# A change to a kernel

A Trainium2 kernel in raw Bass. Each change is traced through the code before it is run; then its result is given, and at the end why.

## The inputs

From the reference program:

~~~python
D_MODEL = 1024
BATCH = 1
SEQ = 256
DEPTH = 2
GRID_W = 64
CTX_LEN = 256
N_MIXERS = 4
DIFF_MIXER = 0
NA_MIXER = 1
GQA_MIXER = 2
CONV_MIXER = 3
HEAD_DIM = 64
ATTN_SCALE = HEAD_DIM ** -0.5
DIFF_HEADS = D_MODEL // (2 * HEAD_DIM)
NA_HEADS = D_MODEL // HEAD_DIM
NA_WR = 8
NA_WC = 16
NA_QC = 16
NA_KC = NA_QC + NA_WC
GQA_Q_HEADS = D_MODEL // HEAD_DIM
GQA_KV_HEADS = 4
GQA_GROUP = GQA_Q_HEADS // GQA_KV_HEADS
ROPE_THETA = 10000.0
Q_BLOCK = 128
CONV_WIDTH = 3
N_EXPERTS = 16
N_GROUPS = 4
GROUP_SIZE = N_EXPERTS // N_GROUPS
GROUP_SCORE_TOPK = 2
TOPK_GROUPS = 1
TOP_K = 2
EXPERT_FF = 512
NORM_EPS = 1e-6
NEG_INF = -1e30
kernel_name = 'hybrid_interleaved_diffusion_trunk_shared_router_moe'
_drawn_inputs = setup_inputs
def setup_inputs(seed: int = 0) -> dict:
    key = jax.random.key(seed)
    keys = iter(jax.random.split(key, 64))
    def nrm(shape, scale):
        return jax.random.normal(next(keys), shape, jnp.float32) * scale
    def gain(shape):
        return 1.0 + nrm(shape, 0.02)
    n_a, n_b, n_c, n_d = (len(range(m, DEPTH, N_MIXERS)) for m in range(N_MIXERS))
    d = D_MODEL
    fan = d ** -0.5
    return {
        'x': nrm((BATCH, SEQ, d), 1.0),
        'c': nrm((BATCH, d), 1.0),
        'ctx': nrm((BATCH, CTX_LEN, d), 1.0),
        'c_ctx': nrm((d,), 1.0),
        'ada_w': nrm((DEPTH, d, 6 * d), 0.5 * fan),
        'ada_b': nrm((DEPTH, 6 * d), 0.02),
        'norm1_g': gain((DEPTH, d)),
        'norm2_g': gain((DEPTH, d)),
        'final_norm_g': gain((d,)),
        'diff_w_qkv': nrm((n_a, d, 3 * d), fan),
        'diff_w_o': nrm((n_a, d, d), fan),
        'diff_lambda_q1': nrm((n_a, HEAD_DIM), 0.1),
        'diff_lambda_k1': nrm((n_a, HEAD_DIM), 0.1),
        'diff_lambda_q2': nrm((n_a, HEAD_DIM), 0.1),
        'diff_lambda_k2': nrm((n_a, HEAD_DIM), 0.1),
        'diff_subln_g': gain((n_a, 2 * HEAD_DIM)),
        'na_w_qkv': nrm((n_b, d, 3 * d), fan),
        'na_w_o': nrm((n_b, d, d), fan),
        'na_rpb': nrm((n_b, NA_HEADS, 2 * NA_WR - 1, 2 * NA_WC - 1), 0.1),
        'gqa_w_qkv': nrm((n_c, d, (GQA_Q_HEADS + 2 * GQA_KV_HEADS) * HEAD_DIM), fan),
        'gqa_w_o': nrm((n_c, GQA_Q_HEADS * HEAD_DIM, d), fan),
        'gqa_q_norm_g': gain((n_c, HEAD_DIM)),
        'gqa_k_norm_g': gain((n_c, HEAD_DIM)),
        'conv_w_in': nrm((n_d, d, 3 * d), fan),
        'conv_w': nrm((n_d, CONV_WIDTH, d), CONV_WIDTH ** -0.5),
        'conv_w_out': nrm((n_d, d, d), fan),
        'router_w': nrm((d, N_EXPERTS), fan),
        'router_bias': nrm((N_EXPERTS,), 0.01),
        'moe_w_gate': nrm((DEPTH, N_EXPERTS, d, EXPERT_FF), fan),
        'moe_w_up': nrm((DEPTH, N_EXPERTS, d, EXPERT_FF), fan),
        'moe_w_down': nrm((DEPTH, N_EXPERTS, EXPERT_FF, d), EXPERT_FF ** -0.5),
    }
def setup_inputs(seed=0):
    import zlib
    import numpy as np
    out = dict(_drawn_inputs(seed))
    spreads = {}
    factors = {'final_norm_g': 9.164, 'diff_subln_g': 3.757, 'na_rpb': 25.848}
    for name, (base, spread) in spreads.items():
        noise = np.random.default_rng([zlib.crc32(name.encode()), seed]).standard_normal(out[name].shape)
        drawn = base * np.exp(spread * noise) if base else spread * noise
        out[name] = jnp.asarray(drawn.astype(out[name].dtype))
    for name, factor in factors.items():
        out[name] = (out[name] * factor).astype(out[name].dtype)
    return out
~~~

## The kernel

This version passes the check below. Parts that the changes do not touch are left out, as marked.

~~~python
import math
from contextlib import ExitStack
import numpy as np
import concourse.bass as bass
from concourse import mybir
F32 = mybir.dt.float32
F32R = mybir.dt.float32r
I32 = mybir.dt.int32
ALU = mybir.AluOpType
ACT = mybir.ActivationFunctionType
X_AXIS = mybir.AxisListType.X
P = 128
D = 1024
KC = D // P
SEQ = 256
CTX = 256
LAYERS = 2
TILES = (SEQ + CTX) // P
CTX_TILES = CTX // P
GRID_W = 64
GRID_H = SEQ // GRID_W
HD = 64
SCALE = HD ** -0.5
EPS = 1e-6
DIFF_HEADS = D // (2 * HD)
NA_HEADS = D // HD
NA_WR, NA_WC = 8, 16
RPB_H, RPB_W = 2 * NA_WR - 1, 2 * NA_WC - 1
# ... lines 29 to 33 left out
STRIP = 512
NEG = 1e30
NO_ROW = 100000
SLOTS = 32
GROUPS = P // SLOTS
MAX_BLOCKS = N_EXP + (2 * (SEQ + CTX) - N_EXP) // SLOTS
BLK_COLS = MAX_BLOCKS + 3
# ... lines 41 to 43 left out
SET_KB = (0, 48, 96)
H_KB, R_KB, EXTRA_KB, ARENA_KB = 144, 160, 168, 184
EXTRA = 3
TILES_OF = [list(range(TILES)), list(range(CTX_TILES, TILES))]
# ... lines 48 to 57 left out
def constants():
    t = np.zeros((P, CONST_COLS), np.float32)
    def put(name, a):
        lo, hi = CONST_AT[name]
# ... lines 62 to 89 left out
def build_trunk(nc, x, c, ctx, c_ctx, ada_w, ada_b, norm1_g, norm2_g, final_norm_g, diff_w_qkv, diff_w_o,
# ... lines 91 to 93 left out
    with ExitStack() as stack:
        def sb(name, shape, dt=F32):
            return stack.enter_context(nc.sbuf_tensor(name, shape, dt))
        def sem(name):
            return stack.enter_context(nc.semaphore(name))
        def over(name, kb, shape, dt=F32):
            with ExitStack() as shared:
                if kb > 0:
                    shared.enter_context(nc.sbuf_tensor(f"below_{name}", [P, kb * 256], F32))
                return shared.enter_context(nc.sbuf_tensor(name, shape, dt))
        x_high = over("x_high", SET_KB[0], [P, KC, TILES * P], F32R)
        w_high = [over(f"w_high_{i}", SET_KB[0] + 16 + 8 * i, [P, KC // 2, STRIP], F32R) for i in range(3)]
        small_in = over("small_in", SET_KB[0] + 40, [P, D])
        mod_part = over("mod_part", SET_KB[0] + 46, [P, STRIP])
        tm_ctx = over("tm_ctx", SET_KB[0] + 40, [P, CTX_TILES, D])
        ada_late = over("ada_late", SET_KB[0], [P, 2, KC, STRIP])
        qT = over("qT", SET_KB[1], [P, KC, TILES * P])
        q_lat = over("q_lat", SET_KB[1], [P, KC, SEQ])
        tm_lat = over("tm_lat", SET_KB[1] + 8, [P, TILES - CTX_TILES, D])
        kT = over("kT", SET_KB[1] + 16, [P, KC, TILES * P])
        val = over("val", SET_KB[1] + 32, [P, TILES, D])
        ring = over("ring", SET_KB[2], [P, 3, KC, STRIP])
        w_low = over("w_low", SET_KB[2], [P, 3, KC, STRIP], F32R)
        ao = over("ao", SET_KB[2] + 32, [P, TILES, D])
# ... lines 118 to 123 stand in the diff
        expert_sets = over("expert_sets", 0, [P, 3, 3, KC * STRIP])
        extra = over("extra", EXTRA_KB, [P, 2, KC * STRIP])
        sb("arena", [P, 256 * ARENA_KB])
        resid = sb("resid", [P, TILES, D])
        cst = sb("cst", [P, CONST_COLS])
        vec = sb("vec", [P, N_VEC])
        adab = sb("adab", [P, LAYERS * 48])
# ... lines 131 to 136 left out
        subln = sb("subln", [P, 1])
        stat = sb("stat", [P, 4, 4 * DIFF_HEADS])
        att = sb("att", [P, 4, 8])
# ... lines 140 to 147 left out
        ps = stack.enter_context(nc.psum_tensor("ps", [P, 8, 512], F32))
        vec_rows = small_in[:, 0:P]
        adab_rows = small_in[:, P:2 * P]
        lam_in = small_in[:, 2 * P:2 * P + 4 * HD].rearrange("p (a b) -> p a b", b=HD)
        lam_products = small_in[:, 4 * P:4 * P + 2 * HD].rearrange("p (a b) -> p a b", b=HD)
# ... lines 153 to 156 left out
        def heads_out(l, t):
            return ao[:, t - TILES_OF[l][0]]
# ... lines 159 to 191 left out
        y_dram = [nc.dram_tensor(f"expert_rows_{l}", [2 * TILES * P, D], F32).ap() for l in range(LAYERS)]
        mod_dram = [nc.dram_tensor(f"mod_rows_{l}", [96, P], F32) for l in range(LAYERS)]
        def const(name, n=None):
            lo, hi = CONST_AT[name]
            return cst[:, lo:hi]
        ident = const("ident")
# ... lines 198 to 211 left out
        s_v = sem("vector_steps")
# ... lines 213 to 233 left out
        s_sc = [sem(f"scores_{l}") for l in range(LAYERS)]
        s_nm = [sem(f"maxima_{l}") for l in range(LAYERS)]
        s_ex = [sem(f"exps_{l}") for l in range(LAYERS)]
        s_pr = sem("diff_probs")
        s_pt = [sem(f"probs_turned_{l}") for l in range(LAYERS)]
        s_pc = [sem(f"probs_turned_copied_{l}") for l in range(LAYERS)]
        s_pv = [sem(f"attended_{l}") for l in range(LAYERS)]
        s_oe = [sem(f"attended_copied_{l}") for l in range(LAYERS)]
        s_on = sem("heads_normalised")
        s_hs = sem("head_squares")
# ... lines 244 to 249 stand in the diff
        s_hst = [sem(f"h2_stored_{l}") for l in range(LAYERS)]
        s_h2t = [sem(f"h2_turned_{l}") for l in range(LAYERS)]
        s_h2A = [sem(f"h2_turned_copied_act_{l}") for l in range(LAYERS)]
        s_lg = [sem(f"logits_{l}") for l in range(LAYERS)]
        s_lgs = sem("logits_scaled")
        s_le = [sem(f"logit_exps_{l}") for l in range(LAYERS)]
        s_ch = [sem(f"choices_{l}") for l in range(LAYERS)]
# ... lines 257 to 289 left out
        qkv_jobs, strips, at = [], [], []
# ... lines 291 to 330 left out
        def strip(l, j):
            return STRIP_AT[strips[l][j][4]]
# ... lines 333 to 348 left out
        def split_weights(eng, l, p, half):
# ... lines 350 to 354 left out
            if eng is nc.scalar:
# ... lines 356 to 361 left out
                eng.copy(high, strip(l, st)[:, ks]).then_inc(s_whi, 1)
# ... lines 363 to 366 left out
        def split_inputs(eng, l, s, half):
            ks, cols = slice(half * KC // 2, (half + 1) * KC // 2), slice(s * CTX, s * CTX + (CTX, SEQ)[s])
            number = sum(HALF_INPUTS[:l]) + 2 * s + half
            if eng is nc.scalar:
                for copied in (s_heA, s_heD):
                    eng.wait_ge(copied[l], s * KC // 2 + (half + 1) * KC // 4)
                eng.copy(x_high[:, ks, cols], hT[:, ks, cols]).then_inc(s_xhi, 1)
# ... lines 374 to 377 left out
        STREAM_BANKS = [(0, 1, 2, 3), (2, 3, 6, 7)]
        def stream_in(eng, l, s):
            for half in range(2):
                j = 2 * half + (eng is nc.vector)
                eng.wait_ge(s_ht[l][s], j + 1)
                for c in range(2):
                    k = 2 * j + c
                    src = ps[:, STREAM_BANKS[s][j], c * 2 * P:(c + 1) * 2 * P]
                    dst = hT[:, k, s * 2 * P:(s + 1) * 2 * P]
                    shift, scale = mod[:, l, k, s:s + 1], mod[:, l, KC + k, s:s + 1]
                    if eng is nc.scalar:
                        eng.activation(dst, src, ACT.Identity, bias=shift, scale=scale).then_inc(s_heA[l], 1)
                    else:
                        eng.tensor_scalar(dst, src, scale, shift, ALU.mult, ALU.add).then_inc(s_heD[l], 1)
                split_inputs(eng, l, s, half)
        qkv_copy, qk_index = [], []
        for l in range(LAYERS):
            n_act = n_dve = n_qk = 0
            copies, index = [], []
            for g, t in qkv_jobs[l]:
                if l == 0 and g < 4 and t >= CTX_TILES:
                    n_dve += 1
                    copies.append(("dve", s_qeD[l], n_dve))
                else:
                    n_act += 1
                    copies.append(("act", s_qeA[l], n_act))
                index.append(n_qk if g < 4 else None)
                n_qk += g < 4
            qkv_copy.append(copies)
# ... lines 407 to 413 stand in the diff
            return CTX_TILES if t < CTX_TILES else TILES
        NT = [len(t) for t in TILES_OF]
        HALF = D // 2
        def scaled(l, m):
            return sum(NT[:l]) + m + 1
        N_KEPT = [4, 2]
        def gate_set(p):
            return p if p < EXTRA else "extra" if p == EXTRA else (p - 1) % 3
        def nth_load(w, p):
            used = [q for q in range(N_EXP) if (q % 3 if w == 2 else gate_set(q)) == (p % 3 if w == 2 else gate_set(p))]
            return used.index(p) + 1, len(used)
# ... lines 425 to 428 left out
        def _(sp):
            def small(dst, src):
                sp.dma_start(dst, src).then_inc(s_small, 16)
# ... lines 432 to 438 left out
            def load_strip(l, j):
                src, g, _, _, slot = strips[l][j]
                last = before_in_slot(l, slot, j)
                if last is not None:
                    _, _, used, value, _ = strips[l][last]
                    sp.wait_ge(used, value)
# ... lines 445 to 448 left out
            sp.dma_start(resid[:, 0:CTX_TILES], ctx.rearrange("a (t p) d -> p (a t) d", p=P)).then_inc(s_x, 16)
            sp.dma_start(resid[:, CTX_TILES:TILES], x.rearrange("a (t p) d -> p (a t) d", p=P)).then_inc(s_x, 16)
            for j in range(2, ADA_QKV + 1):
                load_strip(0, j)
            for i, v in enumerate((diff_lambda_q1, diff_lambda_k1, diff_lambda_q2, diff_lambda_k2)):
                sp.dma_start(lam_in[:, i, :], v.broadcast_to([P, HD])).then_inc(s_late, 16)
            sp.dma_start(rbias[:], router_bias.partition_broadcast(P)).then_inc(s_late, 16)
            sp.dma_start(rw[:], router_w.rearrange("(k p) e -> p k e", p=P)).then_inc(s_late, 16)
            def load_rows(l, targets):
                for i, piece, s in targets:
                    src = bass.AP(mod_dram[l], (piece * KC * 2 + s) * P, [[0, P], [2 * P, KC], [1, P]])
                    sp.dma_start(rows[:, i].rearrange("p (k n) -> p k n", n=P), src).then_inc(s_rows, 16)
# ... lines 461 to 484 left out
            def later_parts(l, p, which, ws, back=3):
                e = expert_at(l, p)
                for w in ws:
                    if w != 1:
                        blocks = sp.value_load(plan[0:1, bass.ds(p + 1 - (3 if w == 2 else back), 1)], min_val=1, max_val=MAX_BLOCKS)
                        sp.wait_ge((m_gu, m_gu, m_dn)[w][l], blocks + (w == 2))
# ... lines 491 to 497 stand in the diff
                    sp.wait_ge(used[l], value)
                    expert_weights(l, w, 2, 2)
                if l == 0:
                    sp.wait_ge(s_we[0], 2 * NT[0])
                    load_rows(0, [(s, 5, s) for s in range(2)])
                sp.wait_ge(s_h[l], NT[l])
                extra_part(l, 0)
                sp.wait_ge(s_hst[l], 16 * NT[l])
                sp.wait_ge(s_lg[l], NT[l] + 1)
# ... lines 507 to 518 left out
            def load_expert_rows(l, pairs):
# ... lines 520 to 522 left out
                for m, t in enumerate(TILES_OF[l]):
                    if m >= 2:
                        sp.wait_ge(s_cb[l], m - 1)
                    for k in range(2):
                        src = y_dram[l][k * TILES * P + m * P:k * TILES * P + (m + 1) * P, :]
                        sp.dma_start(val[:, 2 * (m % 2) + k], src).then_inc(s_yl[l][m % 2], 16)
            for w, used, value in ((0, s_ada, 2 * ADA - 1), (1, s_ada, 2 * ADA), (2, s_adt, 2 * ADA)):
                sp.wait_ge(used, value)
# ... lines 531 to 541 left out
            sp.wait_ge(s_cb[0], NT[0])
            for par in range(2):
                for h in range(NA_HEADS):
                    src = bass.AP(na_rpb.tensor, h * RPB_H * RPB_W + (NA_WR - 1 - 2 - par) * RPB_W + NA_WC - GRID_W,
                                  [[1, GRID_W], [RPB_W, 6], [1, GRID_W]])
                    sp.dma_start(bias[par * GRID_W:(par + 1) * GRID_W, h], src).then_inc(s_bias, 16)
# ... lines 548 to 555 left out
            sp.wait_ge(s_nm[1], len(units[1]))
# ... lines 557 to 560 left out
            for m, t in enumerate(TILES_OF[1]):
                sp.wait_ge(s_fin, m + 1)
                sp.dma_start(out[0, m * P:(m + 1) * P, :], heads_out(1, t)).then_inc(s_out, 16)
            sp.wait_ge(s_out, 16 * NT[1])
        @block.gpsimd
        def _(pool):
# ... lines 567 to 569 left out
            def fill(dst, value):
                fills[0] += 1
                pool.memset(dst, value).then_inc(s_set, 1)
                pool.wait_ge(s_set, fills[0])
            fill(cond[:], 0.0)
            for l in range(LAYERS):
                pool.wait_ge(s_lg[l], NT[l] + 1)
# ... lines 577 to 590 left out
                pool.wait_ge(s_hst[l], 16 * NT[l])
# ... lines 592 to 638 left out
                if l == 0:
                    pool.wait_ge(s_small, 16 * VECTOR_LOADS)
                    pool.wait_ge(s_bias, 16 * 2 * NA_HEADS)
                    valid = const("valid").unsqueeze(1).to_broadcast([P, 6, GRID_W])
                    invalid = const("invalid").unsqueeze(1).to_broadcast([P, 6, GRID_W])
                    for h in range(NA_HEADS):
                        pool.tensor_tensor(bias[:, h], bias[:, h], valid, ALU.mult).then_inc(s_bias_done, 1)
                    for h in range(NA_HEADS):
                        pool.wait_ge(s_bias_done, NA_HEADS)
                        pool.tensor_tensor(bias[:, h], bias[:, h], invalid, ALU.add).then_inc(s_bias_done, 1)
        @block.scalar
        def _(act):
            def square_rows(t, src, dst):
                act.activation(dst, src, ACT.Square, accum_out=stat[:, 0, t:t + 1]).then_inc(s_sq, 1)
# ... lines 653 to 656 left out
            def copy_mod(a):
# ... lines 658 to 660 left out
                act.copy(mod_part[:], ps[:, mod_banks(a)[0]]).then_inc(s_adc, 1)
# ... lines 662 to 665 left out
            def weigh_first(l, m):
                act.wait_ge(s_yl[l][m % 2], 32 * (m // 2 + 1))
                y1 = val[:, 2 * (m % 2)]
                act.activation(y1, y1, ACT.Copy, scale=wts[:, 0, m:m + 1]).then_inc(s_w1[l], 1)
# ... lines 670 to 676 left out
            for l in range(LAYERS):
# ... lines 678 to 681 left out
                if l == 0:
# ... lines 683 to 685 left out
                    act.activation(lam[:, 2:4], lam[:, 0:2], ACT.Exp).then_inc(s_lam_exp, 1)
# ... lines 687 to 692 left out
                def copy_turned(m, g, t):
                    act.wait_ge(s_qt[l], m + 1)
                    src = ps[:, 4 + m % 2].rearrange("p (k t) -> p k t", t=P)
                    kk = slice(4 * (g % 2), 4 * (g % 2) + 4)
                    if g >= 2:
                        act.copy(kT[:, kk, t * P:(t + 1) * P], src).then_inc(s_qc[l], 1)
                        return
                    q_to, t0 = (qT, t) if l == 0 else (q_lat, t - CTX_TILES)
                    act.copy(q_to[:, kk, t0 * P:(t0 + 1) * P], src).then_inc(s_qc[l], 1)
                last = None
                for n, (g, t) in enumerate(qkv_jobs[l]):
# ... lines 704 to 710 left out
                    if qkv_copy[l][n][0] == "act":
                        m = qk_index[l][n]
                        act.wait_ge(s_qm[l], n + 1)
                        if m is None:
                            dst = val[:, t, (g - 4) * STRIP:(g - 3) * STRIP]
                        else:
                            if m >= 2:
                                act.wait_ge(s_qt[l], m - 1)
                            dst = tm(l, 0)[:, (m % 2) * STRIP:(m % 2 + 1) * STRIP]
                        act.activation(dst, ps[:, n % 2], ACT.Copy,
                                       scale=SCALE if g < 2 else 1.0).then_inc(s_qeA[l], 1)
# ... lines 722 to 728 left out
                if l == 0:
                    def exps(u):
                        t, h = units[0][u]
                        nk = key_tiles(t) * P
                        act.wait_ge(s_nm[0], u + 1)
                        if u >= 3:
                            act.wait_ge(s_pt[0], u - 2)
                        for cc in range(2):
                            act.activation(hT[:, 2 * (u % 3) + cc, 0:nk], ps[:, 2 * (u % 2) + cc, 0:nk], ACT.Exp,
                                           bias=att[:, u % 3, cc:cc + 1],
                                           accum_out=att[:, u % 3, 4 + cc:5 + cc]).then_inc(s_ex[0], 1)
                    def copy_probs(u):
                        t, h = units[0][u]
                        nk = key_tiles(t) * P
                        act.wait_ge(s_pt[0], u + 1)
                        if u >= 2:
                            act.wait_ge(s_pv[0], u - 1)
                        act.copy(hT[:, 6 + u % 2, 0:nk], ps[:, (4, 7)[u % 2], 0:nk]).then_inc(s_pc[0], 1)
                    def copy_out(u):
                        t, h = units[0][u]
                        act.wait_ge(s_pv[0], u + 1)
                        act.activation(ps[:, 5, 2 * HD:4 * HD], ps[:, 5, 0:2 * HD], ACT.Square,
                                       accum_out=stat[:, 0, 8 * t + h:8 * t + h + 1]).then_inc(s_hs, 1)
                        act.copy(heads_out(0, t)[:, h * 2 * HD:(h + 1) * 2 * HD], ps[:, 5, 0:2 * HD]).then_inc(s_oe[0], 1)
                    U = len(units[0])
                    for u in range(U + 3):
                        if u < U:
                            exps(u)
                        if u % ATT_STEP == 0 and u // ATT_STEP < 2 * ADA - ADA_ATT:
                            copy_mod(ADA_ATT + u // ATT_STEP)
                        if 2 <= u < U + 2:
                            copy_probs(u - 2)
                        if u >= 3:
                            copy_out(u - 3)
                    act.wait_ge(s_ms, norm_step("sub"))
# ... lines 764 to 784 stand in the diff
                        act.wait_ge(s_lam, 3)
                    for hf in range(2):
# ... lines 787 to 796 stand in the diff
                    if hf == 1:
                        act.wait_ge(s_sq, squares(f"2 of {l}") + 2 * m)
                    act.activation(ps[:, 7], resid[:, t, hf * HALF:(hf + 1) * HALF], ACT.Square,
                                   accum_out=stat[:, 0, 8 * hf + t:8 * hf + t + 1]).then_inc(s_sq, 1)
                def copy_turned_row(m, hf):
                    act.wait_ge(s_h2t[l], 2 * m + hf + 1)
                    if l == 0 and m == NT[0] - 1 and hf == 0:
                        act.wait_ge(s_hst[0], 16 * (NT[0] - 2))
                    act.copy(turned_row(l, m)[:, 4 * hf:4 * hf + 4],
                             ps[:, 2 + hf].rearrange("p (k t) -> p k t", t=P)).then_inc(s_h2A[l], 1)
                def finish_row(m):
                    t = TILES_OF[l][m]
                    square_half(m, 1)
                    copy_turned_row(m, 1)
                    act.wait_ge(s_ms, norm_step(f"2 of {l}") + m)
                    act.activation(stat[:, 2, t:t + 1], stat[:, 1, t:t + 1], ACT.Sqrt).then_inc(s_rt, 1)
# ... lines 813 to 821 stand in the diff
                    square_half(m, 0)
                    copy_turned_row(m, 0)
                    if m >= 1:
                        store_h(m - 1)
                finish_row(NT[l] - 1)
                act.wait_ge(s_lgs, scaled(l, NT[l] - 1))
                act.activation(rt[:, 0, 0:NT[l] * N_EXP], logit_rows[:, 0:NT[l] * N_EXP], ACT.Exp, scale=-1.0).then_inc(s_le[l], 1)
                store_h(NT[l] - 1)
                def keep(m):
                    act.copy(kept(l, m), resid[:, TILES_OF[l][m]]).then_inc(s_keep, 1)
# ... lines 832 to 834 left out
                for m in range(2, NT[l]):
                    keep(m)
                pairs = act.value_load(plan[0:1, N_EXP + 1:N_EXP + 2], min_val=N_EXP // 2, max_val=(MAX_BLOCKS + 1) // 2)
                def copy_block_out(b):
                    act.copy(blk_out[b], ps[:, 5, 0:DG]).then_inc(m_y[l], 1)
                gate = ps[:, 0, 0:FG]
                with act.Fori(0, pairs) as j:
                    act.activation(att[:, 0, 3:4], att[:, 0, 0:1], ACT.Silu)
# ... lines 843 to 863 left out
            for m, t in enumerate(TILES_OF[1]):
                act.wait_ge(s_cb[1], m + 1)
                act.activation(heads_out(1, t), resid[:, t], ACT.Square, accum_out=stat[:, 0, t:t + 1]).then_inc(s_sq, 1)
# ... lines 867 to 869 left out
        def _(dve):
            steps = [0]
            def step(ins):
                steps[0] += 1
                ins.then_inc(s_v, 1)
                dve.wait_ge(s_v, steps[0])
# ... lines 876 to 879 left out
            tt, ts, stt = dve.tensor_tensor, dve.tensor_scalar, dve.scalar_tensor_tensor
# ... lines 881 to 891 left out
            def modulation(l, first, last):
                cols = slice(first * KC, last * KC)
# ... lines 894 to 906 left out
            def norm1(l, t):
# ... lines 908 to 911 left out
                ts(tm(l, t), resid[:, t], stat[:, 3, t:t + 1], None, ALU.mult).then_inc(s_xn[l], 1)
# ... lines 913 to 921 left out
            def router_weights(l):
                dve.wait_ge(s_ada, 2 * ADA)
                for s in range(l, 2):
                    shift, scale = (mod[:, l, piece * KC:(piece + 1) * KC, s].unsqueeze(2).to_broadcast([P, KC, N_EXP]) for piece in (3, 4))
# ... lines 926 to 929 left out
            for l in range(LAYERS):
# ... lines 931 to 955 left out
                for n, (g, t) in enumerate(qkv_jobs[l]):
# ... lines 957 to 973 left out
                    lo = CONST_AT["cos"][0] + 32 * (t - CTX_TILES)
                    cos = cst[:, lo:lo + 32].unsqueeze(1).to_broadcast([P, 16, 32])
                    lo = CONST_AT["sin"][0] + 32 * (t - CTX_TILES)
                    sin = cst[:, lo:lo + 32].unsqueeze(1).to_broadcast([P, 16, 32])
                    src = ps[:, n % 2].rearrange("p (a b) -> p a b", b=32)
                    by_cos = tm(l, 1)[:, 0:STRIP].rearrange("p (a b) -> p a b", b=32)
                    by_sin = tm(l, 1)[:, STRIP:2 * STRIP].rearrange("p (a b) -> p a b", b=32)
                    scale = SCALE if g < 2 else 1.0
# ... lines 982 to 985 left out
                    dst = tm(l, 0)[:, (m % 2) * STRIP:(m % 2 + 1) * STRIP].rearrange("p (a b) -> p a b", b=32)
                    step(tt(dst[:, 0::2], by_cos[:, 0::2], by_sin[:, 1::2], ALU.subtract))
                    sync(tt(dst[:, 1::2], by_cos[:, 1::2], by_sin[:, 0::2], ALU.add), s_qeD[l])
                if l == 0:
                    sum_mod(ADA_ATT - 1)
                    def maxima(u):
                        t, h = units[0][u]
                        nk = key_tiles(t) * P
                        dve.wait_ge(s_sc[0], u + 1)
                        if u >= 3:
                            dve.wait_ge(s_ex[0], 2 * (u - 2))
                        dve.tensor_reduce(att[:, u % 3, 0:2], ps[:, 2 * (u % 2):2 * (u % 2) + 2, 0:nk], X_AXIS, ALU.max,
                                          negate=True).then_inc(s_nm[0], 1)
                    def probs(u):
# ... lines 1000 to 1002 left out
                        dve.wait_ge(s_ex[0], 2 * u + 2)
                        step(dve.reciprocal(a[:, 6:8], a[:, 4:6]))
                        p0, p1 = hT[:, 2 * (u % 3), 0:nk], hT[:, 2 * (u % 3) + 1, 0:nk]
                        step(ts(p1, p1, a[:, 7:8], lam[:, 5:6], ALU.mult, ALU.mult))
                        stt(p0, p0, a[:, 6:7], p1, ALU.mult, ALU.add).then_inc(s_pr, 1)
                    U = len(units[0])
                    for u in range(U + 1):
                        if u < U:
# ... lines 1011 to 1019 left out
                        if u == U - 4:
                            router_weights(0)
                    dve.wait_ge(s_hs, U)
                    dve.wait_ge(s_oe[0], U)
                    sync(mean_square(stat[:, 1], stat[:, 0], 2 * HD), s_ms)
                    dve.wait_ge(s_rt, norm_step("sub"))
                    step(dve.reciprocal(stat[:, 3], stat[:, 2]))
                    def normalise_heads(m):
                        o = heads_out(0, m).rearrange("p (h d) -> p h d", d=2 * HD)
                        r = stat[:, 3, 8 * m:8 * m + 8].unsqueeze(2).to_broadcast([P, DIFF_HEADS, 2 * HD])
                        tt(o, o, r, ALU.mult).then_inc(s_on, 1)
# ... lines 1031 to 1056 stand in the diff
                if l == 0:
                    dve.wait_ge(s_rows, 16 * 6)
                else:
                    dve.wait_ge(s_rows, 16 * (8 + 4))
                def add_out(m, hf):
                    t = TILES_OF[l][m]
                    j = 2 * m + hf
                    cols = slice(hf * HALF, (hf + 1) * HALF)
                    dve.wait_ge(s_wm[l], j + 1)
                    step(tt(ps[:, j % 2], ps[:, j % 2], row(l, 0, t)[:, cols], ALU.mult))
                    sync(tt(resid[:, t, cols], resid[:, t, cols], ps[:, j % 2], ALU.add), s_we[l])
                    step(tt(heads_out(l, t)[:, cols], resid[:, t, cols], row(l, 2, t)[:, cols], ALU.mult))
                def finish_row(m):
                    t = TILES_OF[l][m]
# ... lines 1071 to 1075 left out
                    step(dve.reciprocal(stat[:, 3, t:t + 1], stat[:, 2, t:t + 1]))
                    stt(heads_out(l, t), heads_out(l, t), stat[:, 3, t:t + 1], row(l, 1, t), ALU.mult, ALU.add).then_inc(s_h[l], 1)
                    dve.wait_ge(s_lg[l], m + 2)
                    cols = slice(m * N_EXP, (m + 1) * N_EXP)
                    stt(logit_rows[:, cols], ps[:, 6, cols], stat[:, 3, t:t + 1], logit_shift[:, int(t >= CTX_TILES)],
# ... lines 1081 to 1168 left out
                tt(oh_slot[:, 0:Q], slot, rt[:, 13, 0:Q].unsqueeze(2).to_broadcast([P, Q, SLOTS]), ALU.is_equal).then_inc(s_oh[l], 1)
# ... lines 1170 to 1173 left out
                tt(here, here, dest.unsqueeze(3).to_broadcast([P, 2, nt, BLK_COLS]), ALU.mult).then_inc(s_oh[l], 1)
# ... lines 1175 to 1237 left out
        def _(pe):
            def turn(dst, src, rows_n=P):
                return pe.transpose(dst, src, ident[0:rows_n, 0:rows_n])
# ... lines 1241 to 1265 left out
            def modulation_rows(l):
                pe.wait_ge(s_mod, l + 2)
                turn(ps[0:96, 6, 0:P], mod[:, l].rearrange("p j s -> p (j s)")).then_inc(s_modT, 1)
# ... lines 1269 to 1271 left out
            for l in range(LAYERS):
                def turn_stream(s):
                    pe.wait_ge(s_xn[l], CTX_TILES * (s + 1))
# ... lines 1275 to 1279 left out
                    for j, bank in enumerate(STREAM_BANKS[s]):
                        for c in range(2):
                            for t in range(2):
                                mm = turn(ps[:, bank, (2 * c + t) * P:(2 * c + t + 1) * P],
                                          tm(l, 2 * s + t)[:, (2 * j + c) * P:(2 * j + c + 1) * P])
                        mm.then_inc(s_ht[l][s], 1)
                def turn_qk(n):
                    m = qk_index[l][n]
                    _, copied, value = qkv_copy[l][n]
                    pe.wait_ge(copied, value)
# ... lines 1290 to 1292 left out
                    for k in range(4):
                        mm = (turn_mirrored if mirrored else turn)(ps[:, 4 + m % 2, k * P:(k + 1) * P],
                                  tm(l, 0)[:, (m % 2) * STRIP + k * P:(m % 2) * STRIP + (k + 1) * P])
                    mm.then_inc(s_qt[l], 1)
                for n, (g, t) in enumerate(qkv_jobs[l]):
# ... lines 1298 to 1305 left out
                    if n >= 2:
                        kind, copied, value = qkv_copy[l][n - 2]
                        pe.wait_ge(copied, value)
                    pos, job, is_last = qkv_pos[l][n]
                    half_strip = HALF_STRIPS * l + 2 * pos
                    for k in range(KC):
                        half = k // (KC // 2)
                        if k % (KC // 2) == 0:
                            if pos == 0:
                                pe.wait_ge(s_xlo, sum(HALF_INPUTS[:l]) + 2 * (t // CTX_TILES) + half + 1)
# ... lines 1316 to 1320 left out
                        for i, (x_part, w_part) in enumerate(((x_high, high), (x_high, low), (x_low, high))):
                            mm = pe.matmul(ps[:, n % 2], x_part[:, k, tok], w_part, start=(k == 0 and i == 0),
                                           stop=(k == KC - 1 and i == 2))
                        if k == KC // 2 - 1 and is_last:
                            mm.then_inc(s_half, 1)
                    mm.then_inc(s_qm[l], 1)
# ... lines 1327 to 1342 left out
                for _, copied, value in qkv_copy[l][-2:]:
                    pe.wait_ge(copied, value)
                if l == 0:
                    def scores(u):
                        t, h = units[0][u]
                        nk = key_tiles(t) * P
                        if u >= 2:
                            pe.wait_ge(s_ex[0], 2 * (u - 1))
                        for cc in range(2):
                            dims = slice(cc * HD, (cc + 1) * HD)
                            mm = pe.matmul(ps[:, 2 * (u % 2) + cc, 0:nk], qT[dims, h, t * P:(t + 1) * P],
                                           kT[dims, h, 0:nk], start=True, stop=True)
                        mm.then_inc(s_sc[0], 1)
                    def turn_probs(u):
                        t, h = units[0][u]
                        pe.wait_ge(s_pr, u + 1)
                        if u >= 2:
                            pe.wait_ge(s_pc[0], u - 1)
                        for k in range(key_tiles(t)):
                            mm = turn(ps[:, (4, 7)[u % 2], k * P:(k + 1) * P], hT[:, 2 * (u % 3), k * P:(k + 1) * P])
                        mm.then_inc(s_pt[0], 1)
                    def attend(u):
                        t, h = units[0][u]
                        nk = key_tiles(t)
                        pe.wait_ge(s_pc[0], u + 1)
                        if u >= 1:
                            pe.wait_ge(s_oe[0], u)
                        for k in range(nk):
                            mm = pe.matmul(ps[:, 5, 0:2 * HD], hT[:, 6 + u % 2, k * P:(k + 1) * P],
                                           val[:, k, h * 2 * HD:(h + 1) * 2 * HD], start=(k == 0), stop=(k == nk - 1))
                        mm.then_inc(s_pv[0], 1)
                    U = len(units[0])
                    for u in range(U + 3):
                        if u < U:
# ... lines 1377 to 1379 left out
                        if 2 <= u < U + 2:
# ... lines 1381 to 1388 left out
                else:
                    def scores1(pair):
                        if pair >= 4:
                            pe.wait_ge(s_ex[1], pair - 2)
                        for u in (pair, pair + 1):
                            t, h = units[1][u]
                            dims = slice(h % 2 * HD, (h % 2 + 1) * HD)
                            pe.matmul(ps[:, u % 4], q_lat[dims, h // 2, (t - CTX_TILES) * P:(t - CTX_TILES + 1) * P], kT[dims, h // 2, :],
                                      start=True, stop=True).then_inc(s_sc[1], 1)
                    def turn_probs1(u):
                        pe.wait_ge(s_ex[1], u + 1)
# ... lines 1400 to 1436 stand in the diff
                    for hf in range(2):
                        j = 2 * m + hf
                        if j >= 2:
                            pe.wait_ge(s_we[l], j - 1)
# ... lines 1441 to 1449 stand in the diff
                            if hf == 0 and m >= 1 and k == 1:
                                turn_row(m - 1, 1)
                            if hf == 0 and m >= 1 and k == KC - 2:
                                logits(m - 1, 1)
                            if hf == 1 and k == KC // 2:
                                turn_row(m, 0)
                def turn_row(m, hf):
                    t = TILES_OF[l][m]
                    pe.wait_ge(s_we[l], 2 * m + hf + 1)
                    if m >= 1:
                        pe.wait_ge(s_h2A[l], 2 * (m - 1) + hf + 1)
                    for k in range(4):
                        mm = turn(ps[:, 2 + hf, k * P:(k + 1) * P], resid[:, t, (4 * hf + k) * P:(4 * hf + k + 1) * P])
                    mm.then_inc(s_h2t[l], 1)
                def logits(m, hf):
                    t = TILES_OF[l][m]
                    pe.wait_ge(s_h2A[l], 2 * m + hf + 1)
                    for k in range(4 * hf, 4 * hf + 4):
                        mm = pe.matmul(ps[:, 6, m * N_EXP:(m + 1) * N_EXP], turned_row(l, m)[:, k, :],
# ... lines 1469 to 1475 stand in the diff
                pe.wait_ge(s_mod, 4 + l)
                one = const("block")[:, 1:2].to_broadcast([P, P])
                for s in range(l, 2):
# ... lines 1479 to 1492 stand in the diff
                both = rt[:, 10:12, :].rearrange("p i w -> p (i w)")
                pe.matmul(ps[:, 4, 0:w + N_EXP], const("before"), both[:, 0:w + N_EXP], start=True, stop=False)
                for j in range(nt):
                    later = both[:, j * N_EXP:(j + 1) * N_EXP].unsqueeze(1).to_broadcast([P, nt - j, N_EXP])
                    mm = pe.matmul(ps[:, 4, (j + 1) * N_EXP:w + N_EXP].rearrange("p (a b) -> p a b", b=N_EXP), ones, later,
                                   start=False, stop=(j == nt - 1))
                mm.then_inc(s_rk[l], 1)
                pe.wait_ge(s_oh[l], 2)
                for q in range(2 * nt):
                    for g in range(GROUPS):
                        mm = pe.matmul(ps[g * SLOTS:(g + 1) * SLOTS, 4, P:P + BLK_COLS], oh_slot[:, q], oh_blk[:, q],
                                       start=(q == 0), stop=(q == 2 * nt - 1), skip_group_check=True)
                mm.then_inc(s_tab[l], 1)
                def block_products(bank, n_out, lhs_T, n_chunks, weights):
                    for k in range(n_chunks):
                        for g in range(GROUPS):
                            mm = pe.matmul(ps[g * SLOTS:(g + 1) * SLOTS, bank, 0:n_out], lhs_T[:, k, :], weights(k, g),
                                           start=(k == 0), stop=(k == n_chunks - 1), skip_group_check=True)
                    return mm
# ... lines 1512 to 1587 left out
~~~

## The check

Each version is built for the chip and then run in the instruction-level simulator with its race detector on. The run must end, and the outputs must be finite and agree with the reference within bounds. A version can fail by a data race, a semaphore race, a deadlock, NaN or inf, wrong values, a read of memory that it has not written, or a refusal by the build. The simulator fills memory that was never written with NaN and refuses most reads of bytes that still belong to an earlier tile.

## Change 1, to the kernel above

~~~diff
--- before.py
+++ after.py
@@ -118,6 +118,9 @@
         hT = over("hT", H_KB, [P, KC, TILES * P])
         x_low = over("x_low", H_KB, [P, KC, TILES * P], F32R)
         moe = over("moe", H_KB, [P, KC * TILES * P])
+        o_lat = over("o_lat", H_KB, [P, KC, SEQ])
+        prob = over("prob", H_KB + 8, [P, 4, TILES * P])
+        prob_T = over("prob_T", SET_KB[2] + 32, [P, 2, 2, TILES, SEQ])
         tm_all = over("tm_all", R_KB, [P, TILES, D])
         rows = over("rows", R_KB, [P, 6, D])
         bias = over("bias", R_KB, [P, NA_HEADS, 6, GRID_W])
@@ -244,6 +247,7 @@
         s_w1 = [sem(f"first_experts_weighed_{l}") for l in range(LAYERS)]
         s_ot = [sem(f"o_turned_{l}") for l in range(LAYERS)]
         s_oc = [sem(f"o_turned_copied_{l}") for l in range(LAYERS)]
+        s_rc = sem("sums_inverted")
         s_wm = [sem(f"wo_products_{l}") for l in range(LAYERS)]
         s_we = [sem(f"wo_added_{l}") for l in range(LAYERS)]
         s_h = [sem(f"h2_ready_{l}") for l in range(LAYERS)]
@@ -407,7 +411,12 @@
             qk_index.append(index)
         N_QK = [sum(i is not None for i in qk_index[l]) for l in range(LAYERS)]
         units = [[(t, h) for t in TILES_OF[0] for h in range(DIFF_HEADS)],
-                 [(t, h) for t in TILES_OF[1] for h in range(NA_HEADS)]]
+                 [(t, 2 * g + c) for g in range(NA_HEADS // 2) for t in TILES_OF[1] for c in range(2)]]
+        HEAD_PAIRS = NA_HEADS // 2
+        def row_sums(u):
+            return att[:, u % 4:u % 4 + 2, 4 * (u // 4 % 2) + 2:4 * (u // 4 % 2) + 3]
+        def inverse_sums(u, n=1):
+            return att[:, u % 4:u % 4 + n, 4 * (u // 4 % 2) + 3:4 * (u // 4 % 2) + 4]
         def mod_banks(a):
             return (6, 7) if a < ADA_ATT else (6, 6)
         def key_tiles(t):
@@ -491,7 +500,7 @@
                         sp.sem_inc(s_turn_sp, 1)
                     expert_weights(l, w, e, which[w == 2])
             def load_experts(l):
-                for w, used, value in ((0, s_sc, len(units[l])), (1, s_sc, len(units[l])), (2, s_pv, len(units[l]))):
+                for w, used, value in ((0, s_sc, len(units[l])), (1, s_sc, len(units[l])), (2, s_pv, (len(units[0]), HEAD_PAIRS)[l])):
                     sp.wait_ge(used[l], value)
                     expert_weights(l, w, 1, 1)
                 for w, used, value in ((0, s_wm, 2 * NT[l] - 1), (1, s_wm, 2 * NT[l])):
@@ -764,21 +773,23 @@
                     act.activation(stat[:, 2], stat[:, 1], ACT.Sqrt).then_inc(s_rt, 1)
                 else:
                     def copy_probs1(u):
+                        t, h = units[1][u]
                         act.wait_ge(s_pt[1], u + 1)
-                        if u >= 2:
-                            act.wait_ge(s_pv[1], u - 1)
-                        act.copy(hT[:, 4 + u % 2], ps[:, (4, 7)[u % 2]]).then_inc(s_pc[1], 1)
+                        if u >= 8:
+                            act.wait_ge(s_pv[1], u // 4 - 1)
+                        cols = slice((t - CTX_TILES) * P, (t - CTX_TILES + 1) * P)
+                        act.copy(prob_T[:, u // 4 % 2, h % 2, :, cols],
+                                 ps[:, (4, 7)[u % 2]].rearrange("p (k q) -> p k q", q=P)).then_inc(s_pc[1], 1)
                     U = len(units[1])
-                    for u, (t, h) in enumerate(units[1]):
-                        act.wait_ge(s_nm[1], u + 1)
-                        if u >= 4:
-                            act.wait_ge(s_pt[1], u - 3)
-                        act.activation(hT[:, u % 4], ps[:, u % 4], ACT.Exp, bias=att[:, u % 4, 0:1],
-                                       accum_out=att[:, u % 4, 2:3]).then_inc(s_ex[1], 1)
+                    for u in range(U + 2):
+                        if u < U:
+                            act.wait_ge(s_nm[1], u + 1)
+                            if u >= 4:
+                                act.wait_ge(s_pt[1], u - 3)
+                            act.activation(prob[:, u % 4], ps[:, u % 4], ACT.Exp, bias=att[:, u % 4, 4 * (u // 4 % 2):4 * (u // 4 % 2) + 1],
+                                           accum_out=att[:, u % 4, 4 * (u // 4 % 2) + 2:4 * (u // 4 % 2) + 3]).then_inc(s_ex[1], 1)
                         if u >= 2:
                             copy_probs1(u - 2)
-                    copy_probs1(U - 2)
-                    copy_probs1(U - 1)
                 def turned_out(m):
                     t = TILES_OF[l][m]
                     if l == 0 and m == 0:
@@ -787,10 +798,7 @@
                         act.wait_ge(s_ot[l], 2 * m + hf + 1)
                         dst = hT[:, 4 * hf:4 * hf + 4, t * P:(t + 1) * P]
                         src = ps[:, 4 + hf].rearrange("p (k t) -> p k t", t=P)
-                        if l == 0:
-                            act.activation(dst, src, ACT.Copy, scale=subln[:, 0:1]).then_inc(s_oc[l], 1)
-                        else:
-                            act.copy(dst, src).then_inc(s_oc[l], 1)
+                        act.activation(dst, src, ACT.Copy, scale=subln[:, 0:1]).then_inc(s_oc[l], 1)
                 def square_half(m, hf):
                     t = TILES_OF[l][m]
                     act.wait_ge(s_we[l], 2 * m + hf + 1)
@@ -813,9 +821,10 @@
                 def store_h(m):
                     act.wait_ge(s_h[l], m + 1)
                     act.dma_start(h_dram[l][m * P:(m + 1) * P, :], heads_out(l, TILES_OF[l][m])).then_inc(s_hst[l], 16)
-                turned_out(0)
+                if l == 0:
+                    turned_out(0)
                 for m in range(NT[l]):
-                    if m + 1 < NT[l]:
+                    if l == 0 and m + 1 < NT[l]:
                         turned_out(m + 1)
                     if m >= 1:
                         finish_row(m - 1)
@@ -1031,26 +1040,31 @@
                     normalise_heads(0)
                 else:
                     dve.wait_ge(s_bias_done, 2 * NA_HEADS)
-                    def scale_out(u):
-                        t, h = units[1][u]
-                        dve.wait_ge(s_ex[1], u + 1)
-                        step(dve.reciprocal(att[:, u % 4, 3:4], att[:, u % 4, 2:3]))
-                        dve.wait_ge(s_pv[1], u + 1)
-                        ts(heads_out(1, t)[:, h * HD:(h + 1) * HD], ps[:, 5 + u % 2, 0:HD], att[:, u % 4, 3:4], None,
-                           ALU.mult).then_inc(s_oe[1], 1)
-                    for u, (t, h) in enumerate(units[1]):
-                        a = att[:, u % 4]
-                        lo = 2 - 2 * (t - CTX_TILES)
-                        dve.wait_ge(s_sc[1], u + 1)
-                        loc = ps[:, u % 4, CTX:CTX + SEQ]
-                        step(tt(loc, loc, bias[:, h, lo:lo + GRID_H].rearrange("p r c -> p (r c)"), ALU.add))
-                        dve.tensor_reduce(a[:, 0:1], ps[:, u % 4], X_AXIS, ALU.max, negate=True).then_inc(s_nm[1], 1)
-                        if u >= 3:
-                            scale_out(u - 3)
+                    def invert_sums(u):
+                        dve.wait_ge(s_ex[1], u + 2)
+                        dve.reciprocal(inverse_sums(u, 2), row_sums(u)).then_inc(s_rc, 1)
+                    def scale_out(g):
+                        dve.wait_ge(s_pv[1], g + 1)
+                        in_order = o_lat[:, g].rearrange("p (b q) -> p b q", q=GRID_W)[:, :, ::-1]
+                        o, r = (ps[:, 5 + g % 2, i * SEQ:(i + 1) * SEQ].rearrange("p (b q) -> p b q", q=GRID_W) for i in range(2))
+                        step(dve.tensor_copy(in_order, r))
+                        tt(in_order, o, in_order, ALU.mult).then_inc(s_oe[1], 1)
+                    U = len(units[1])
+                    for u in range(U + 8):
+                        if u < U:
+                            t, h = units[1][u]
+                            lo = 2 - 2 * (t - CTX_TILES)
+                            dve.wait_ge(s_sc[1], u + 1)
+                            loc = ps[:, u % 4, CTX:CTX + SEQ]
+                            step(tt(loc, loc, bias[:, h, lo:lo + GRID_H].rearrange("p r c -> p (r c)"), ALU.add))
+                            dve.tensor_reduce(att[:, u % 4, 4 * (u // 4 % 2):4 * (u // 4 % 2) + 1], ps[:, u % 4], X_AXIS, ALU.max,
+                                              negate=True).then_inc(s_nm[1], 1)
+                        if u % 2 == 1 and 3 <= u < U + 3:
+                            invert_sums(u - 3)
+                        if u % 4 == 0 and u >= 8:
+                            scale_out(u // 4 - 2)
                         if u == 8:
                             router_weights(1)
-                    for u in range(len(units[1]) - 3, len(units[1])):
-                        scale_out(u)
                 if l == 0:
                     for m in range(1, TILES):
                         normalise_heads(m)
@@ -1400,37 +1414,40 @@
                         if u >= 2:
                             pe.wait_ge(s_pc[1], u - 1)
                         for k in range(TILES):
-                            mm = turn(ps[:, (4, 7)[u % 2], k * P:(k + 1) * P], hT[:, u % 4, k * P:(k + 1) * P])
+                            mm = turn(ps[:, (4, 7)[u % 2], k * P:(k + 1) * P], prob[:, u % 4, k * P:(k + 1) * P])
                         mm.then_inc(s_pt[1], 1)
-                    def attend1(u):
-                        t, h = units[1][u]
-                        pe.wait_ge(s_pc[1], u + 1)
-                        if u >= 2:
-                            pe.wait_ge(s_oe[1], u - 1)
+                    def attend1(g):
+                        if g >= 2:
+                            pe.wait_ge(s_oe[1], g - 1)
+                        pe.wait_ge(s_rc, 2 * g + 2)
+                        for u in range(4 * g, 4 * g + 4):
+                            t, h = units[1][u]
+                            pe.matmul(ps[h % 2 * HD:(h % 2 + 1) * HD, 5 + g % 2, SEQ + (t - CTX_TILES) * P:SEQ + (t - CTX_TILES + 1) * P],
+                                      inverse_sums(u).rearrange("p a b -> p (a b)").to_broadcast([P, HD]), ident, start=True, stop=True,
+                                      skip_group_check=True)
+                        pe.wait_ge(s_pc[1], 4 * g + 4)
                         for k in range(TILES):
-                            mm = pe.matmul(ps[:, 5 + u % 2, 0:HD], hT[:, 4 + u % 2, k * P:(k + 1) * P],
-                                           val[:, k, h * HD:(h + 1) * HD], start=(k == 0), stop=(k == TILES - 1))
+                            for c in range(2):
+                                h = 2 * g + c
+                                mm = pe.matmul(ps[c * HD:(c + 1) * HD, 5 + g % 2, 0:SEQ], val[:, k, h * HD:(h + 1) * HD],
+                                               prob_T[:, g % 2, c, k], start=(k == 0), stop=(k == TILES - 1), skip_group_check=True)
                         mm.then_inc(s_pv[1], 1)
                     U = len(units[1])
-                    for u in range(U + 3):
+                    for u in range(U + 4):
                         if u < U and u % 2 == 0:
                             scores1(u)
                         if 2 <= u < U + 2:
                             turn_probs1(u - 2)
-                        if u >= 3:
-                            attend1(u - 3)
+                        if u % 4 == 3 and u >= 7:
+                            attend1(u // 4 - 1)
                 def turn_out(m):
                     t = TILES_OF[l][m]
-                    if l == 0:
-                        pe.wait_ge(s_on, m + 1)
-                    elif m == 0:
-                        pe.wait_ge(s_oe[1], len(units[1]))
+                    pe.wait_ge(s_on, m + 1)
                     for hf in range(2):
                         if m >= 1:
                             pe.wait_ge(s_oc[l], 2 * (m - 1) + hf + 1)
                         for k in range(4):
-                            mm = (turn_mirrored if l == 1 else turn)(
-                                ps[:, 4 + hf, k * P:(k + 1) * P], heads_out(l, t)[:, (4 * hf + k) * P:(4 * hf + k + 1) * P])
+                            mm = turn(ps[:, 4 + hf, k * P:(k + 1) * P], heads_out(l, t)[:, (4 * hf + k) * P:(4 * hf + k + 1) * P])
                         mm.then_inc(s_ot[l], 1)
                 def project_out(m):
                     t = TILES_OF[l][m]
@@ -1441,9 +1458,10 @@
                         if m == 0:
                             wait_strip(pe, l, at[l]["wo", hf])
                         for k in range(KC):
-                            if hf == 0 and k % (KC // 2) == 0:
-                                pe.wait_ge(s_oc[l], 2 * m + k // (KC // 2) + 1)
-                            mm = pe.matmul(ps[:, j % 2], hT[:, k, t * P:(t + 1) * P], strip(l, at[l]["wo", hf])[:, k, :],
+                            if l == 0 and hf == 0 and k % (KC // 2) == 0:
+                                pe.wait_ge(s_oc[0], 2 * m + k // (KC // 2) + 1)
+                            heads_T = hT[:, k, t * P:(t + 1) * P] if l == 0 else o_lat[:, k, m * P:(m + 1) * P]
+                            mm = pe.matmul(ps[:, j % 2], heads_T, strip(l, at[l]["wo", hf])[:, k, :],
                                            start=(k == 0), stop=(k == KC - 1))
                             if k == KC - 1:
                                 mm.then_inc(s_wm[l], 1)
@@ -1469,7 +1487,10 @@
                                        router_w2[:, int(t >= CTX_TILES), k, :], start=(k == 0), stop=(k == KC - 1))
                     if hf == 1:
                         mm.then_inc(s_lg[l], 1)
-                turn_out(0)
+                if l == 0:
+                    turn_out(0)
+                else:
+                    pe.wait_ge(s_oe[1], HEAD_PAIRS)
                 if l == 0:
                     pe.wait_ge(s_late, 16 * LATE_LOADS)
                     pe.wait_ge(s_modR, 2)
@@ -1479,14 +1500,13 @@
                     mm = pe.matmul(ps[:, 6, (TILES + s) * N_EXP:(TILES + s + 1) * N_EXP], one, logit_shift[:, s], start=True, stop=True)
                 mm.then_inc(s_lg[l], 1)
                 for m in range(NT[l]):
-                    if m + 1 < NT[l]:
+                    if l == 0 and m + 1 < NT[l]:
                         turn_out(m + 1)
                     project_out(m)
                     logits(m, 0)
                 turn_row(NT[l] - 1, 1)
                 logits(NT[l] - 1, 1)
                 pe.wait_ge(s_set, l + 2)
-                pe.wait_ge(s_oc[l], 2 * NT[l])
                 pe.wait_ge(s_ch[l], 1)
                 nt = NT[l]
                 w = nt * N_EXP
~~~

### Trace

1. Hunks in order.
 - New views: `o_lat` (144 KB, 8 KB), `prob` (152 KB, 8 KB), `prob_T` (128 KB, 16 KB).
 - New semaphore `s_rc`.
 - `units[1]` becomes head pair, tile, head; `row_sums` and `inverse_sums` pick columns of `att`.
 - SP waits `s_pv` for 8 instead of 32 in layer 1.
 - ACT: exps go to `prob`, turned probabilities to `prob_T`; layer 1 loses `turned_out`.
 - DVE: `invert_sums` and a new `scale_out(g)` into `o_lat`.
 - PE: `attend1(g)` with reciprocal-broadcast matmuls, banks 5 and 6; `turn_out` is layer 0 only; `project_out` reads `o_lat` in layer 1; one final `s_oc` wait is dropped.

2. Unit order. u = 4g + 2·tile + c, h = 2g + c. u=0: (t2, h0); u=1: (t2, h1); u=2: (t3, h0); u=31: (t3, h15). `scores1(pair)` takes u and u+1, which share t and differ in c, so row halves 0–63 and 64–127 go to different banks u%4. No two row tiles share a bank.

3. Placement. `prob` is 4·512·4 = 8192 B at 152–160 KB; `o_lat` is 8·256·4 = 8192 B at 144–152 KB; `prob_T` is 2·2·4·256·4 = 16384 B at 128–144 KB. They do not overlap each other, and they lie over `hT`/`x_low` and over `ao`/slot 2 of `ring` and `w_low`. Could qkv matmuls still read `x_low` or `w_low` there? `exps` follow `s_nm`, which follows `s_sc`, from scores that PE issues after every qkv matmul. The Trainium skill states that MATMULs start and complete in program order. The old code wrote only `ao[:, 0:2]` in layer 1's attention (128–136 KB), so 136–144 KB is newly used during attention. A 16 KB strip in slot 2 would already have met the old writes to `ao`. The slot table itself is not printed.

4. `prob` and the score banks. `exp(4)` waits `s_pt[1]` ≥ 1, so turn 0 has read `prob[:, 0]`. `scores1(4)` waits `s_ex` ≥ 2, freeing banks 0 and 1. These reuse distances agree with u%4.

5. `prob_T`. `copy_probs1(8)` writes set 0 again and waits `s_pv[1]` ≥ 8//4−1 = 1, that is `attend1(0)`. u=31 waits 6, that is g=5, the last user of set 1. `attend1(g)` waits `s_pc` ≥ 4g+4. The source `p (k q)` and destination `[P, 4, 128]` match, with keys on partitions.

6. `att` columns. The maximum is in column 0 or 4, the sum in 2 or 6, the inverse in 3 or 7, alternating by g. Could `exp(8)` overwrite sum 0 before it is inverted? `exp(8)` waits `s_nm` ≥ 9; the DVE emits that reduce after `invert_sums(0)` (trip 3), with several `step` waits between, and VectorE is a strict FIFO. Could `invert_sums(8)` (trip 11) overwrite inverse 0 under the PE? Trip 8 ran `scale_out(0)`, which waited `s_pv` ≥ 1, so those matmuls had ended. In general `scale_out(g-2)` is at trip 4g and `invert_sums(4g)` at 4g+3.

7. Counts of `s_rc`. Odd trips 3 to 33 invert 0, 2, ..., 30: 16 increments. `attend1(g)` wants 2g+2: 2, then 16 for g=7. Only DVE increments it. `s_ex` ≥ u+2 at u=30 is 32, the exact total.

8. Deadlock, first trips. PE trip 7 runs turn 5 (needs `s_ex` 6, `s_pc` 4), then `attend1(0)` (needs `s_rc` 2 from DVE trip 5 and `s_pc` 4 from ACT trip 5). ACT trip 5 needs `s_nm` 6, from DVE trip 5, from scores issued at PE trip 4. DVE trip 8 needs scores 8, issued at PE trip 8 after `attend1(0)`, then `s_pv` 1. No cycle.
 Middle, g=3: PE trip 19 needs `s_oe` 2 (DVE trip 12), `s_rc` 8 (DVE trip 17) and `s_pc` 16 (ACT trip 17). DVE trips 16 and 17 need `s_pv` 3 (PE trip 15) and scores 17 (PE trip 16). It advances.
 Last: PE trip 35 gives g=7; ACT trip 33 copies 31; DVE trip 36 scales g=7. `s_pv` and `s_oe` total 8, matching `HEAD_PAIRS` in SP and PE.

9. The broadcast matmul. Stationary `[P, 64]` repeats the inverse; moving is `ident`; out[d, q] = inv[q]. It fills columns 256–511 in both partition halves over four units. Then the value matmuls use `start=(k == 0)` on columns 0–255. Does this start spoil the sums? The Trainium skill's PSUM page says `first_mm` clears bits, not data, over bank × written quadrants. The sums are complete and need no more adding. The c=0 group owns quadrants 0–1 and c=1 quadrants 2–3, so interleaving over k cannot clear the other's bits.

10. Banks 5 and 6. `attend1(g)` with g ≥ 2 waits `s_oe` ≥ g−1, so DVE has finished g−2 on that bank. At g=0, bank 5 was last read by `copy_turned` on ACT; `s_rc` ≥ 2 follows `s_ex` ≥ 4, after those copies in ACT's FIFO. Bank 6 is next used by the `logit_shift` matmuls, behind `s_oe` ≥ 8.

11. `scale_out`. `tensor_copy` reads PSUM and writes SBUF; `step` orders it; `tt` has one PSUM and one SBUF input, which is legal, and updates element by element in place. The reversal: the bias pattern has partition step +1 with offset `NA_WC - GRID_W`, so queries are mirrored inside each 64 block, and `[:, :, ::-1]` over q=64 undoes exactly that. Partition c·64+d of chunk g is feature 128g + 64c + d, as `wo` expects. The builder's handling of `::-1`, and of merging two size-1 dims, is not printed.

12. Removed waits. `s_oc[l] >= 2*NT[l]` in layer 0 is already met by `project_out(3)`, which waits 2·3+1+1 = 8. In layer 1 it also guarded bank 4; its last reader is now copy 30, covered by `s_pc` ≥ 32 in `attend1(7)`. The `subln` branch is now reached only in layer 0.

13. Early loads by SP. `q_lat` and `kT` are freed at `s_sc` 32, `val` at `s_pv` 8, after the last value matmul. Bytes of `ao` are rewritten by `add_out` only after `s_wm`, behind all reads of `prob_T`.

14. `turned_row(1, m)` is defined in left-out lines. If it lay in 144–152 KB, `copy_turned_row(0, 0)` would meet `o_lat` while the PE still reads it for later products. The printed lines do not place it, so this stays a residual risk.

15. Weighing. No printed line yields a fault. The riskiest new access is the sums sharing a bank with the accumulating values, closed by start clearing bits only and by `pe.wait_ge(s_oe[1], g - 1)`. The forecast is a pass, with the unseen place of `turned_row` the main doubt and a data race the likeliest alternative.

Verdict before the run: it passes the check (chance of passing: 77 in 100).

### Result

The version passed the check. It also gave the right result on a Trainium2 chip.

## Why change 1 passed

A near version failed with a data race:

~~~text
RaceCondition: Single-core race (core 0)
WRITE(o_lat) without proper synchronization with prior op WRITE(o_lat) which is DVE instruction #620, but this WRITE is only synchronized with DVE instructions through #619.
Prior Instruction I-3503 : DVE TensorTensor wait:S[vector_steps]>=243 out=[dt.float32@o_lat_set+1855:[[2048, 128], [64, 4], [-1, 64]]] in=[dt.float32@ps_set+3072:[[4096, 128], [1, 256]], dt.float32@o_lat_set+1855:[[2048, 128], [64, 4], [-1, 64]]] op=AluOpType.mult  update:S[attended_copied_1]++1
[cut]
~~~

From that version to this one:

~~~diff
--- before.py
+++ after.py
@@ -1066,5 +1066,4 @@
                         if u == 8:
                             router_weights(1)
-                    scale_out(HEAD_PAIRS - 1)
                 if l == 0:
                     for m in range(1, TILES):
~~~

The near version broke at the tail of the DVE loop, where `scale_out` runs behind the scores. `for u in range(U + 8):` with U = 32 ends at trip 39, and `if u % 4 == 0 and u >= 8:` fires at trips 8, 12, ..., 36, so g runs 0 to 7 once each. Inside a call, `step(dve.tensor_copy(in_order, r))` orders the copy before the multiply. The multiply only increments `s_oe[1]`, and DVE does not wait for it. That is safe because the next call writes a different `o_lat[:, g]`.

The near version appended `scale_out(HEAD_PAIRS - 1)`, a second g = 7. The message fits: `o_lat_set+1855` is 7·256 + 63, the reversed start of chunk 7, and `ps_set+3072` is bank 6 = 5 + 7 % 2. Prior instruction I-3503 is the trip-36 multiply. The unnamed second write is likely the repeated `tensor_copy`; its `s_pv` wait is already met and orders nothing on `o_lat`.

The deciding rule comes from the message, which wants a DVE write synchronized with the previous DVE write of those bytes. The Trainium skill's VectorE page agrees in kind: it measures same-engine read-after-write as unsafe without a semaphore.

The trace in hindsight. The forecast was right. Step 8 came nearest to the deciding fact with "DVE trip 36 scales g=7" and the total of 8 for `s_oe`: the loop already serves the last group. Step 11 covered the order of copy and multiply through `step`, but no step asked about two calls on one chunk.

Step 10 left bank 6 before its first use at g = 1 unexamined. Step 14 rested on the left-out `turned_row`, step 3 partly on the unprinted slot table, and step 11 left the builder's `::-1` and dim merge open. The check and the chip run show no failure from any of these; the placement of `turned_row` itself stays unprinted.

To carry over. When a loop is extended to drain a delayed stage, count which groups its last trips already serve before accepting or dropping a tail call. Off the PE, a repeated same-engine write of the same bytes needs a wait or an explicit drain that covers the earlier write.
